# A change to a kernel

A Trainium2 kernel in raw Bass. Each change is traced through the code before it is run; then its result is given, and at the end why.

## The inputs

From the reference program:

~~~python
D_MODEL = 1024
BATCH = 1
SEQ = 512
DEPTH = 1
DEC_BATCH = 1
DEC_SEQ = 32
PAST_LEN = 256
CHUNK = 64
EPS = 1e-6
MLA_HEADS = 8
Q_LORA = 256
KV_LORA = 128
NOPE_DIM = 64
ROPE_DIM = 32
V_DIM = 64
ROPE_THETA = 10000.0
QBLK = 128
GLA_HEADS = 4
GLA_DK = 128
GLA_DV = 256
GATE_RANK = 16
GATE_TEMP = 16.0
GLA_BLOCK = 16
N_GROUPS = 4
EXPERTS_PER_GROUP = 8
N_EXPERTS = 32
TOP_K = 2
EXPERT_FF = 512
ROUTE_BLOCK = 128
IN_SPLITS = (Q_LORA, KV_LORA, ROPE_DIM, GLA_HEADS * GLA_DK, GLA_HEADS * GLA_DK, GLA_HEADS * GLA_DV, GATE_RANK, GLA_HEADS * GLA_DV, D_MODEL, D_MODEL)
IN_COLS = Q_LORA + KV_LORA + ROPE_DIM + 2 * GLA_HEADS * GLA_DK + 2 * GLA_HEADS * GLA_DV + GATE_RANK + 2 * D_MODEL
kernel_name = "streaming_mla_gla_hier_moe"
~~~

## The kernel

This version passes the check below. Parts that the changes do not touch are left out, as marked.

~~~python
from contextlib import ExitStack
import numpy as np
import concourse.bass as bass
from concourse import mybir
ALU = mybir.AluOpType
ACT = mybir.ActivationFunctionType
AX = mybir.AxisListType
F32 = mybir.dt.float32
F32R = mybir.dt.float32r
BF16 = mybir.dt.bfloat16
U32 = mybir.dt.uint32
I32 = mybir.dt.int32
P = 128
D = 1024
SEQ, DEC, PAST = 512, 32, 256
TOK = SEQ + DEC
HALF = TOK // 2
NT = 5
# ... lines 19 to 21 left out
HEADS, Q_LORA, KV_LORA, NOPE, ROPE, VD = 8, 256, 128, 64, 32, 64
QK = NOPE + ROPE
ATT_SCALE = float(1.0 / np.sqrt(QK))
GH, DK, DV, RANK = 4, 128, 256, 16
# ... lines 26 to 30 left out
NBLK = NE + NOVER
PAIRS = NE // 2
NSETS = 3
# ... lines 34 to 44 left out
CONST_AT = {}
# ... lines 46 to 52 left out
def shape_constants():
    c = np.zeros((P, NCONST), np.float32)
    def put(name, a):
        at, n = CONST_AT[name]
# ... lines 57 to 72 left out
    put("base", np.arange(NE) * float(SLOTS))
    put("steps", np.arange(1, 9) * float(SLOTS))
# ... lines 75 to 80 left out
    put("blk_start", np.arange(1, NBLK) * float(SLOTS))
    put("tok_p", (r[:, None] + 1) * valid)
    put("tok_i", np.arange(NT) * float(P) * valid)
    put("half", (r[:, None] >= SLOTS) - 4.0)
    return c
EARLY_GR = 4
# ... lines 87 to 101 stand in the diff
WT = weight_tiles()
# ... lines 103 to 123 stand in the diff
LAST_OUT = {}
for _o, (_k, _j, _w) in enumerate(OUT):
    if _w is not None:
# ... lines 127 to 133 stand in the diff
    return DEC, SEQ, SEQ, PAST + DEC
def split_columns(n):
    return 4 * P if WT[n][0] == "wa" else D
class Steps:
    def __init__(self, eng, sem):
        self.eng, self.sem, self.n = eng, sem, 0
# ... lines 140 to 144 left out
def hT_high(nc, act, i, hTf_ready, hT_hi, hT_f, hT_hi_ready):
    act.wait_ge(hTf_ready, i + 1)
    nc.scalar.copy(hT_hi[:, :, i * P:i * P + ROWS[i]], hT_f[i][:, :, 0:ROWS[i]]).then_inc(hT_hi_ready, 1)
# ... lines 148 to 162 left out
def _build(nc, t, ctx):
    def sem(name):
        return ctx.enter_context(nc.semaphore(name))
    def flat(name):
        return t[name].rearrange("a b c -> (a b) c")
    BASE = 16512
    class Region:
        def __init__(self, at):
            self.at = at
        def __call__(self, name, shape, dt=F32, after=None):
            n = 1
            for s in shape[1:]:
                n *= s
            size = n * mybir.dt.size(dt)
            h = nc.alloc_sbuf_tensor_at(name, shape, dt, offset=self.at)
            self.at += (size + 31) // 32 * 32
            return h
    R = Region(BASE)
    X = R("x_rows", [P, NT, D])
    cst = R("cst", [P, NCONST])
    mean256 = R("mean256", [P, P])
    mean128 = R("mean128", [P, P])
    ones = R("ones", [P, P])
    eps_col = R("eps_col", [P, 1])
    qlow = R("qlow", [1, P], BF16)
    khigh = R("khigh", [1, P], BF16)
    g_mix = R("g_mix", [P, KD])
    g_q = R("g_q", [P, 2])
    g_kv = R("g_kv", [P, 1])
# ... lines 192 to 197 stand in the diff
    w_g2 = R("w_g2", [RANK + 1, GH * DK])
    st_x = R("st_x", [P, 6, NT])
    meta = R("meta", [1, NOVER + 1], I32)
    G1 = R("gather_at", [P, NBLK])
    S1 = R("scatter_at", [P, NBLK])
    gidx = R("gidx", [P, 1], U32)
    sidx = [R(f"sidx{n}", [P, 1], U32) for n in range(2)]
    gate = R("gate", [P, 2, NT])
    RING = R.at
    raw = [R(f"raw{n}", [P, D]) for n in range(NRAW)]
    whi = [R(f"whi{n}", [P, D], F32R) for n in range(NHIGH)]
    wlo = [R(f"wlo{n}", [P, D], F32R) for n in range(NSPLIT)]
    HT = R.at
    hT_hi = R("hT_hi", [P, KD, TOK], F32R)
    hT_lo = R("hT_lo", [P, KD, TOK], F32R)
    ARENA = R.at
    LAST = 229344
    A = Region(ARENA)
    oa_hi = A("oa_hi", [P, 4, TOK], F32R)
    oa_lo = A("oa_lo", [P, 4, TOK], F32R)
    glr = A("glr", [RANK + 1, TOK])
    AFTER_OA = A.at
    w_kv = A("w_kv", [P, D])
    ckvA = A("ckvA", [P, KEYS])
    kpeA = A("kpeA", [P, KEYS])
    VALUES = A.at
    V = A("V", [P, 7, HEADS * VD])
# ... lines 225 to 234 stand in the diff
    kr = A("kr", [P, TOK])
# ... lines 236 to 241 stand in the diff
    cqs = Q_("cqs", [P, 2, TOK])
    rq = Q_("rq", [P, TOK])
    S_ = Region(SM)
# ... lines 245 to 284 stand in the diff
    E_ = Region(YT)
# ... lines 286 to 292 stand in the diff
    K_ = Region(RING)
    xsb = K_("xsb", [P, D])
# ... lines 295 to 298 left out
    W_ = Region(K_.at)
    parts = [W_(f"we{n}", [P, 4096]) for n in range(3 * NSETS)]
    we = [parts[1:4], parts[4:7], [parts[0], parts[7], parts[8]]]
    PART = 16384
    assert K_.at + PART >= HT and K_.at + 6 * PART <= YT and K_.at + 7 * PART <= MG and W_.at >= F_.at
    RT = W_.at
    M_ = Region(RING + 4096)
# ... lines 306 to 313 left out
    vacant = M_("vacant", [P, NBLK])
    assert M_.at <= K_.at
    Z_ = Region(K_.at + PART)
    zc = [Z_(f"zc{n}", [P, 2, D]) for n in range(NT)]
    zo = [Z_(f"zo{n}", [P, D]) for n in range(NT)]
    def con(name, rows=P):
        at, n = CONST_AT[name]
        return cst[0:rows, at:at + n]
    proj = ctx.enter_context(nc.psum_tensor("proj", [P, 2, 2, 512], F32))
    bank = ctx.enter_context(nc.psum_tensor("bank", [P, 4, 512], F32))
    rows = nc.dram_tensor("token_rows", (TOK, D), F32, kind="Internal").ap()
    ys = nc.dram_tensor("expert_out", (4 * TOK, FF), F32, kind="Internal").ap()
# ... lines 326 to 334 left out
    proj_read = [sem(f"proj_read{n}") for n in range(2)]
# ... lines 336 to 354 left out
    proj_done = sem("proj_done")
# ... lines 356 to 360 left out
    q_ready = sem("q_ready")
    cache_T = sem("cache_T")
# ... lines 363 to 392 left out
    S_ready = sem("S_ready")
# ... lines 394 to 399 left out
    mg_ready = sem("mg_ready")
# ... lines 401 to 446 left out
    y_ready = sem("y_ready")
    y_last = sem("y_last")
# ... lines 449 to 454 stand in the diff
    consts_set = sem("consts_set")
    act_seq, dve_seq = sem("act_seq"), sem("dve_seq")
    def chunk_views(L, c):
# ... lines 458 to 460 left out
        def part(at, n):
            return ex[:, at:at + n]
        late = exq[c % 2]
        return (part(0, n0).rearrange("p (h s l) -> p h s l", h=GH, s=ns),
                part(n0, n1).rearrange("p (h s l) -> p h s l", h=GH, s=ns),
                part(n0 + n1, n1).rearrange("p (h l) -> p h l", h=GH),
                late[:, 0:n1].rearrange("p (h l) -> p h l", h=GH),
                late[:, GH * P:GH * P + GH].rearrange("p (h l) -> p h l", h=GH))
    T_ = Region(RT)
# ... lines 470 to 492 left out
    def _(sp):
        def weight_source(n):
            kind, j = WT[n]
            dst = raw[n % NRAW]
# ... lines 497 to 514 left out
        def load_weights(n):
            if n >= NRAW:
                sp.wait_ge(w_split, n - NRAW + 1)
            for dst, src in weight_source(n):
                sp.dma_start(dst, src).then_inc(w_loaded[n % NRAW], 16)
# ... lines 520 to 531 left out
        for part in range(2):
            sp.dma_start(w_kv[:, part * FF:(part + 1) * FF].rearrange("p (h c) -> p h c", c=NOPE),
                         w_ukv.rearrange("p (h t c) -> p t h c", t=2, c=NOPE)[:, part]).then_inc(kv_loaded, 16)
        sp.dma_start(caches[:, 0, :, :], t["cache_ckv"].rearrange("a b (c p) d -> p (a b c) d", p=P)).then_inc(caches_loaded, 16)
# ... lines 536 to 549 stand in the diff
                sp.dma_start(t["krope_prompt"].rearrange("a b (c p) d -> p (a b c) d", p=P), kbuf[:, 0:4, :]).then_inc(lat_stored, 16)
# ... lines 551 to 564 stand in the diff
            src = w[e:e + 1] if isinstance(e, int) else w[bass.ds(e, 1)]
            sp.dma_start(we[s][part][:, :], src.rearrange("o p n -> (o p) n")).then_inc(we_loaded[s][part], 16)
        sp.wait_ge(proj_done, OUT_INDEX["wb", 7] + 1)
# ... lines 568 to 573 stand in the diff
            sp.wait_ge(h2_ready, i + 1)
            sp.dma_start(rows[i * P:i * P + ROWS[i], :], h2[0:ROWS[i], i, :]).then_inc(rows_stored, 16)
# ... lines 576 to 596 left out
        with sp.If(n_more > 0):
            with sp.Fori(0, NOVER) as b:
                with sp.If(b < n_more):
                    e = sp.value_load(meta[0:1, bass.ds(b, 1)], min_val=0, max_val=NE - 1)
                    sp.wait_ge(more_free, b + 1)
                    for part in range(3):
                        w = (w_eg, w_eu, w_ed)[part]
                        sp.dma_start(we[0][part][:, :], w[bass.ds(e, 1)].rearrange("o p n -> (o p) n")).then_inc(more_w, 16)
# ... lines 605 to 609 left out
        for i in range(NT):
# ... lines 611 to 614 left out
            dst = flat("y_prompt")[i * P:(i + 1) * P, :] if i < 4 else flat("y_sample")
            sp.dma_start(dst, zo[i][0:ROWS[i], :]).then_inc(y_stored, 16)
        sp.wait_ge(y_stored, 16 * NT)
        sp.wait_ge(S_stored, 32)
        sp.wait_ge(lat_stored, 64)
    @block.gpsimd
    def _(pool):
        def split(n):
            c = split_columns(n)
            pool.wait_ge(w_high, n + 1)
            if n >= NSPLIT:
                pool.wait_ge(proj_done, LAST_OUT[n - NSPLIT] + 1)
# ... lines 627 to 632 left out
        def low_output(h):
            two = slice(2 * h, 2 * h + 2)
            pool.wait_ge(ob_high, h + 1)
            nc.gpsimd.tensor_tensor(ob_lo[:, two, :], gqk[:, two, :], ob_hi[:, two, :].bitcast(F32),
                                    ALU.subtract).then_inc(ob_ready, 1)
        def gate_output(h):
# ... lines 639 to 646 stand in the diff
                gate_output(h)
            for h in low_outputs_after.get(WT[n], ()):
# ... lines 649 to 662 left out
        for c in range(2):
            nc.gpsimd.tensor_tensor(q_i[:, c * NT:(c + 1) * NT, :], is_blk[:, c * NT:(c + 1) * NT, :],
                                    con("tok_i").unsqueeze(2).to_broadcast([P, NT, NBLK]), ALU.mult)
# ... lines 666 to 691 left out
                    pool.wait_ge(more_stored, b * 16 + 16)
                    pool.sem_inc(more_free, 1)
# ... lines 694 to 699 stand in the diff
            nc.gpsimd.tensor_tensor(zo[i][0:r, :], zo[i][0:r, :], g_fin[0:r, :], ALU.mult).then_inc(y_ready, 1)
    @block.tensor
    def _(pe):
        ident = con("ident")
        emitted = [0]
        def take(kind, j):
            o = emitted[0]
            assert OUT[o][:2] == (kind, j), (OUT[o], kind, j)
            emitted[0] += 1
            if o >= 2:
                pe.wait_ge(proj_read[o % 2], o // 2)
            return o, o % 2
        def add_x(slot, j):
            for i in range(NT):
                r = ROWS[i]
                for half in range(2):
                    a, b = max(i * P, half * HALF), min(i * P + r, (half + 1) * HALF)
                    if a < b:
# ... lines 718 to 731 stand in the diff
                    pe.wait_ge(ob_ready, k // 2 + 1)
                at = (k * 4 + j % 4) * P if kind == "uq" else k * P
                for half in range(2):
                    mm = pe.matmul(proj[:, slot, half, 0:HALF], w[:, at:at + P], r[:, k, half * HALF:(half + 1) * HALF],
# ... lines 736 to 742 stand in the diff
            pe.wait_ge(xn_ready, i + 1)
            if i >= 2:
                pe.wait_ge(hTf_ready, i - 1)
            for k in range(KD):
                at = (k % 4) * P
                mm = pe.transpose(bank[:, 2 * (i % 2) + k // 4, at:at + r], xn[i % 2][0:r, k * P:(k + 1) * P], ident[0:r, 0:r])
            mm.then_inc(xT_ready, 1)
        pe.wait_ge(hT_ready, NT)
        product("cq", 0)
        product("cq", 1)
        product("kv", 0)
        product("kr", 0)
        product("gr", 0)
        pe.wait_ge(consts_set, 1)
        pe.wait_ge(hTf_ready, NT)
        pe.wait_ge(proj_read[1], OUT_INDEX["cq", 1] // 2 + 1)
        pe.wait_ge(proj_read[0], OUT_INDEX["cq", 0] // 2 + 1)
# ... lines 760 to 764 left out
        pe.wait_ge(proj_read[0], OUT_INDEX["kv", 0] // 2 + 1)
# ... lines 766 to 774 left out
        mm.then_inc(cache_T, 1)
# ... lines 776 to 783 left out
        pe.transpose(bank[0:DEC, 2, 256:256 + ROPE], kpeA[64:96, SEQ + PAST:KEYS], ident[64:96, 64:96]).then_inc(out_T, 1)
# ... lines 785 to 790 left out
        for b in range(7):
            o, slot = take("V", b)
            r = P if b < 6 else DEC
            pe.matmul(proj[0:r, slot, 0, :], ckvA[:, b * P:b * P + r], w_kv[:, FF:2 * FF], start=True, stop=True)\
                .then_inc(proj_done, 1)
        def keys(hp):
            o, slot = take("K", hp)
            for half in range(2):
                mm = pe.matmul(proj[:, slot, half, 0:KEYS // 2], w_kv[:, hp * P:(hp + 1) * P],
                               ckvA[:, half * (KEYS // 2):(half + 1) * (KEYS // 2)], start=True, stop=True)
            mm.then_inc(proj_done, 1)
        def scores(u):
            hp, i, a = UNITS[u]
            h = 2 * hp + a
            r, q0, k0, n = unit_shape(i)
            if i == 0 and a == 0:
                ko = OUT_INDEX["K", hp]
                pe.wait_ge(proj_read[ko % 2], ko // 2 + 1)
                pe.wait_ge(q_ready, h + 2)
# ... lines 810 to 821 left out
        def turn_probs(u):
            hp, i, a = UNITS[u]
# ... lines 824 to 830 left out
        def pv(u):
            hp, i, a = UNITS[u]
            h = 2 * hp + a
# ... lines 834 to 839 left out
            for b, kr_, vb in blocks:
                mm = pe.matmul(bank[64 * a:64 * a + 64, 3, 0:r],
                               V[0:kr_, vb, h * VD:(h + 1) * VD], probT[u % 2][0:kr_, b * r:(b + 1) * r],
                               start=(b == 0), stop=(b == len(blocks) - 1))
            mm.then_inc(pv_done, 1)
        keys(0)
        keys(1)
        NU = len(UNITS)
# ... lines 848 to 864 stand in the diff
            if c == 4:
                pe.wait_ge(gate_abs, 1)
# ... lines 867 to 871 left out
        def decays(c):
# ... lines 873 to 877 left out
            for h in range(GH):
                mm = pe.matmul(bank[:, cum_bank(c), h * P:h * P + L], la[0:L, c, h * DK:(h + 1) * DK], con("tri16")[0:L, 0:L],
                               start=True, stop=True)
            mm.then_inc(cum_done, 1)
        def turn_values(j):
            o = OUT_INDEX["gv", j]
            pe.wait_ge(proj_read[o % 2], o // 2 + 1)
# ... lines 885 to 900 left out
        for c in range(NT):
# ... lines 902 to 918 left out
            if c >= 1:
                pe.wait_ge(attT_copied, c)
# ... lines 921 to 928 stand in the diff
            if c == 4:
                pe.wait_ge(state_loaded, 16)
                state = S_smp
            elif c:
                pe.wait_ge(S_ready, c)
                state = S_st
            for n in range(8):
                h = n // 2
                out = proj[:, slot, n // 4, (n % 4) * P:(n % 4) * P + L]
# ... lines 938 to 940 left out
            mm.then_inc(proj_done, 1)
            o, slot = take("st", c)
            pe.wait_ge(kdT_copied, c + 1)
            for h in range(GH):
                mm = pe.matmul(proj[:, slot, h // 2, (h % 2) * DV:(h % 2 + 1) * DV], kdT[0:L, h, :],
                               vtok[0:L, c, h * DV:(h + 1) * DV], start=True, stop=True)
            mm.then_inc(proj_done, 1)
        def o_mean(h):
            o, slot = take("om", h)
            pe.wait_ge(osq_ready, h + 1)
            for half in range(2):
                for j in range(2):
# ... lines 953 to 971 stand in the diff
            pe.wait_ge(x_loaded[i], 32)
        pe.wait_ge(w_rt_ready, 1)
# ... lines 974 to 980 left out
        for j in range(8):
            product("wo", j)
# ... lines 983 to 985 left out
        def x2_rows(i):
# ... lines 987 to 991 left out
            else:
                _, slot = take("x2", i)
# ... lines 994 to 1013 left out
        at = bank[:, 3, 0:NBLK]
# ... lines 1015 to 1020 left out
        pe.wait_ge(proj_read[0], len([o for o in range(len(OUT)) if o % 2 == 0]))
        pe.wait_ge(proj_read[1], len([o for o in range(len(OUT)) if o % 2 == 1]))
# ... lines 1023 to 1042 left out
        def pair(it, m):
# ... lines 1044 to 1048 left out
            for s in range(2):
                u = 2 * m + s
                w = we[u % NSETS]
                for part in range(2):
                    pe.wait_ge(we_loaded[u % NSETS][part], it * 32 + 16 * (u // NSETS) + 16)
# ... lines 1054 to 1082 left out
    def _(act):
        step = Steps(act, act_seq)
        need = [0] * NRAW
        def high(n):
# ... lines 1087 to 1089 left out
            nc.scalar.copy(whi[n % NHIGH][:, 0:c], raw[n % NRAW][:, 0:c]).then_inc(w_high, 1)
        def out_of(kind, j):
            o = OUT_INDEX[kind, j]
            act.wait_ge(proj_done, o + 1)
            w = OUT[o][2]
            if w is not None and LAST_OUT[w] == o and w + NHIGH < len(WT):
                high(w + NHIGH)
            return o, proj[:, o % 2, :, 0:HALF]
        def halves(ap):
            return ap.rearrange("p (a b) -> p a b", a=2)
        def root_mean_square(junk, src, out, done):
            step(nc.scalar.activation(junk, src, ACT.Square, accum_out=out))
            step.settle()
            nc.scalar.activation(out, out, ACT.Sqrt, scale=1.0 / D, bias=eps_col[0:out.shape[0], :]).then_inc(done, 1)
# ... lines 1104 to 1116 left out
        def output_gate(j):
            o, ps = out_of("gr", j)
            nc.scalar.activation(halves(grs[:, j, :]), ps, ACT.Silu).then_inc(proj_read[o % 2], 1)
        for j in range(2):
            o, ps = out_of("cq", j)
            nc.scalar.copy(halves(cq[:, j, :]), ps)
            nc.scalar.activation(halves(cqs[:, j, :]), ps, ACT.Square).then_inc(proj_read[o % 2], 1)
        o, ps = out_of("kv", 0)
        nc.scalar.copy(halves(kvr[:, :]), ps)
        nc.scalar.activation(halves(kvs[:, :]), ps, ACT.Square).then_inc(proj_read[o % 2], 1)
        o, ps = out_of("kr", 0)
        act.wait_ge(consts_set, 1)
        nc.scalar.copy(halves(kr[:, :]), ps)
        nc.scalar.copy(halves(glr[0:RANK, :]), ps[0:RANK]).then_inc(proj_read[o % 2], 1)
        act.wait_ge(xn_ready, NT)
        output_gate(0)
        for n, root in enumerate((rq, rk)):
            act.wait_ge(lat_mean, n + 1)
            nc.scalar.activation(halves(root[:, :]), bank[:, 2 * n:2 * n + 2, 0:HALF], ACT.Sqrt, bias=eps_col[:, :]).then_inc(lat_rms, 1)
        for j in range(1, EARLY_GR):
            output_gate(j)
        for h in range(HEADS):
            o, ps = out_of("uq", h)
            nc.scalar.mul(halves(qT[:, h, :]), ps, -ATT_SCALE).then_inc(proj_read[o % 2], 1)
        for b in range(7):
            o, _ = out_of("V", b)
            r = P if b < 6 else DEC
            nc.scalar.copy(V[0:r, b, :], proj[0:r, o % 2, 0, :]).then_inc(proj_read[o % 2], 1)
        def keys(hp):
            o, _ = out_of("K", hp)
            if hp >= 2:
                act.wait_ge(scores_ready, 10 * (hp - 1))
            if hp == 0:
                act.wait_ge(cqn_ready, 1)
            for a in range(2):
                last = nc.scalar.copy(kcat[hp % 2][0:NOPE, a, :].rearrange("p (c k) -> p c k", c=2),
                                      proj[64 * a:64 * a + 64, o % 2, :, 0:KEYS // 2])
            last.then_inc(proj_read[o % 2], 1)
        keys(0)
        keys(1)
        def exps(u):
            hp, i, a = UNITS[u]
# ... lines 1159 to 1164 left out
        def copy_turned(u):
            _, i, _ = UNITS[u]
# ... lines 1167 to 1169 left out
                act.wait_ge(pv_done, u - 1)
            if i < 4:
                nc.scalar.copy(probT[u % 2][:, 0:n], bank[:, 2, 0:n]).then_inc(probT_copied, 1)
# ... lines 1173 to 1195 stand in the diff
            nc.scalar.activation(la[0:L, c, :], bank[0:L, c % 4, :], ACT.Abs).then_inc(gate_abs, 1)
        act.wait_ge(gate_abs, NT)
        for func, scale, bias in ((ACT.Exp, -1.0, 0.0), (ACT.Ln, 1.0, 1.0)):
# ... lines 1199 to 1202 left out
        def copy_decays(c):
# ... lines 1204 to 1209 left out
            nc.scalar.copy(bS[:, :, 0:L], bank[:, cum_bank(c), :].rearrange("p (h l) -> p h l", h=GH)[:, :, 0:L]).then_inc(bS_ready, 1)
        def exponentials(c):
# ... lines 1212 to 1215 left out
            if c >= 2:
                act.wait_ge(S_ready, c - 1)
# ... lines 1218 to 1221 left out
        for j in range(8):
            o, ps = out_of("gv", j)
            if j >= 2:
                act.wait_ge(gvT_done, j - 1)
            nc.scalar.copy(halves(gvT[j % 2][:, :]), ps).then_inc(proj_read[o % 2], 1)
            if j == EARLY_CUM:
# ... lines 1228 to 1233 stand in the diff
                copy_decays(c + 1)
            act.wait_ge(kdT_done, c + 1)
            if c:
                act.wait_ge(proj_done, OUT_INDEX["st", c - 1] + 1)
            nc.scalar.copy(kdT[0:L, :, :], bank[0:L, 3, :].rearrange("p (h l) -> p h l", h=GH)).then_inc(kdT_copied, 1)
            act.wait_ge(attT_done, c + 1)
            nc.scalar.copy(attT[0:L, :, 0:L], bank[0:L, 2, :].rearrange("p (h l) -> p h l", h=GH)[:, :, 0:L])\
# ... lines 1241 to 1248 stand in the diff
        def o_squares(h):
            if h >= 2:
                act.wait_ge(proj_done, OUT_INDEX["om", h - 2] + 1)
            nc.scalar.activation(osq[h % 2][:, :, :], gqk[:, 2 * h:2 * h + 2, :], ACT.Square).then_inc(osq_ready, 1)
        def o_root(h):
            o, ps = out_of("om", h)
            if h >= 2:
                act.wait_ge(og_ready, h - 1)
            nc.scalar.activation(halves(ors[h % 2][:, :]), ps, ACT.Sqrt, bias=eps_col[:, :]).then_inc(proj_read[o % 2], 1)
# ... lines 1258 to 1289 stand in the diff
            out_of("wb", j)
        for j in range(8):
            o, ps = out_of("wo", j)
            nc.scalar.copy(halves(yT[:, j, :]), ps).then_inc(x2T_read, 1)
            act.wait_ge(x2T_read, j + 1)
            act.sem_inc(proj_read[o % 2], 1)
        act.wait_ge(logits_done, 1)
        nc.scalar.copy(halves(lgT[:, :]), bank[0:64, 2:4, 0:HALF]).then_inc(lgT_copied, 1)
# ... lines 1298 to 1304 left out
        nc.scalar.activation(st_x[:, 1, :], st_x[:, 1, :], ACT.Sqrt, scale=1.0 / D, bias=eps_col[:, :]).then_inc(x2_rms, 1)
        act.wait_ge(x2_inv, 1)
        for i in range(NT):
            r = ROWS[i]
            act.wait_ge(x2_ready, i + 1)
            nc.scalar.mul(h2[0:r, i, :], X[0:r, i, :], st_x[0:r, 4, i:i + 1]).then_inc(h2_ready, 1)
# ... lines 1311 to 1314 left out
        def pair(it, m):
            for s in range(2):
                act.wait_ge(up_done, it * (2 * NSETS) + 2 * m + s + 1)
                nc.scalar.activation(hg[0:SLOTS, s, :], proj[0:SLOTS, s, 0, :], ACT.Silu).then_inc(silu_done, 1)
# ... lines 1319 to 1322 left out
        with act.If(n_more > 0):
            with act.Fori(0, NOVER) as b:
                with act.If(b < n_more):
                    act.wait_ge(more_up, b + 1)
                    nc.scalar.activation(hg[0:SLOTS, 0, :], proj[0:SLOTS, 0, 0, :], ACT.Silu).then_inc(more_silu, 1)
        def last_scale(i):
            r = ROWS[i]
            act.wait_ge(comb_inv, i + 1)
            nc.scalar.mul(zo[i][0:r, :], X[0:r, i, :], st_x[0:r, 5, i:i + 1]).then_inc(y_scaled, 1)
# ... lines 1332 to 1338 left out
    def _(dve):
        step = Steps(dve, dve_seq)
        v = nc.vector
        def out_of(kind, j):
            o = OUT_INDEX[kind, j]
            dve.wait_ge(proj_done, o + 1)
            return o, proj[:, o % 2, :, 0:HALF]
        def halves(ap):
            return ap.rearrange("p (a b) -> p a b", a=2)
# ... lines 1348 to 1394 left out
        for dst, c0, n in ((0, 0, SEQ), (SEQ + PAST, SEQ, DEC)):
# ... lines 1396 to 1399 left out
        dve.wait_ge(proj_read[o % 2], o // 2 + 1)
# ... lines 1401 to 1412 left out
        dve.wait_ge(cache_T, 1)
# ... lines 1414 to 1419 left out
        v.tensor_copy(kbuf[0:DEC, 4, :], bank[0:DEC, 2, 256:256 + ROPE]).then_inc(out_copied, 1)
# ... lines 1421 to 1426 left out
        for h in range(HEADS):
            o = OUT_INDEX["uq", h]
            dve.wait_ge(proj_read[o % 2], o // 2 + 1)
            rotate(qT[:, h, :], ((qT[64:96, h, :], 0, TOK),), q_ready)
        def maximum(u):
            hp, i, a = UNITS[u]
# ... lines 1433 to 1435 left out
        def normalise(u):
            hp, i, a = UNITS[u]
# ... lines 1438 to 1443 left out
        def copy_out(w):
            hp, i, _ = UNITS[2 * w]
# ... lines 1446 to 1450 left out
            v.tensor_tensor(oa_lo[:, hp, q0:q0 + r], src, oa_hi[:, hp, q0:q0 + r].bitcast(F32), ALU.subtract).then_inc(oa_done, 1)
# ... lines 1452 to 1467 left out
        def exponents(c):
# ... lines 1469 to 1484 left out
            v.tensor_tensor(exKd, b[:, :, L - 1:L].to_broadcast([P, GH, L]), b, ALU.subtract).then_inc(ex_arg, 1)
# ... lines 1486 to 1506 left out
        def new_state(c):
            _, _, _, _, exD = chunk_views(ROWS[c], c)
            o, _ = out_of("st", c)
            new = proj[:, o % 2, :, :].rearrange("p a (n v) -> p (a n) v", v=DV)
            state = S_smp if c == 4 else S_st
            if c == 0:
                step(v.tensor_copy(state[:, :, :], new))
            else:
                if c == 4:
                    dve.wait_ge(state_loaded, 16)
                for h in range(GH):
                    step(v.scalar_tensor_tensor(state[:, h, :], state[:, h, :], exD[:, h, :], new[:, h, :], ALU.mult, ALU.add))
# ... lines 1519 to 1527 stand in the diff
            if c:
                dve.wait_ge(attT_done, c)
            v.tensor_tensor(att[0:L, :, 0:L], bank[0:L, 1, :].rearrange("p (h l) -> p h l", h=GH)[:, :, 0:L],
# ... lines 1531 to 1536 stand in the diff
            o = OUT_INDEX["om", h]
            r2 = ors[h % 2]
            dve.wait_ge(proj_read[o % 2], o // 2 + 1)
            inverse(r2[:, :], r2[:, :])
            dve.wait_ge(og_gated, h + 1)
            og = gqk[:, 2 * h:2 * h + 2, :]
# ... lines 1543 to 1567 stand in the diff
            v.tensor_tensor(mg_lo[:, j, :], mtmp[:, :], mg_hi[:, j, :].bitcast(F32), ALU.subtract).then_inc(mg_ready, 1)
            dve.wait_ge(mg_ready, j + 1)
        dve.wait_ge(proj_done, OUT_INDEX["wo", 7] + 1)
        step(v.memset(LG[:, :, :], 0.0))
        for i in range(NT):
# ... lines 1573 to 1575 left out
            if i not in (0, 3):
                dve.wait_ge(x2_ready, i + 1)
                dve.sem_inc(proj_read[OUT_INDEX["x2", i] % 2], 1)
# ... lines 1579 to 1583 left out
        for r, a, b in ((P, 0, 4), (DEC, 4, 5)):
            step(v.tensor_tensor(LG[0:r, a:b, :], raw_logits[0:r, a:b], st_x[0:r, 4, a:b].unsqueeze(2).to_broadcast([r, b - a, GROUPS + NE]),
# ... lines 1586 to 1732 left out
        def combine(i):
# ... lines 1734 to 1736 left out
            step(v.scalar_tensor_tensor(xi, zc[i][0:r, 0, :], gate[0:r, 0, i:i + 1], xi, ALU.mult, ALU.add))
            step.settle()
            v.scalar_tensor_tensor(xi, zc[i][0:r, 1, :], gate[0:r, 1, i:i + 1], xi, ALU.mult, ALU.add).then_inc(comb_done, 1)
        combine(0)
        for i in range(NT):
            if i + 1 < NT:
                combine(i + 1)
            dve.wait_ge(comb_rms, i + 1)
# ... lines 1745 to 1750 stand in the diff
       "w_branch_a", "w_branch_b", "w_out", "w_router_group", "b_router_group", "w_router_expert",
       "b_router_expert", "w_exp_gate", "w_exp_up", "w_exp_down", "g_norm_final"]
OUTS = [("y_prompt", (1, SEQ, D)), ("y_sample", (1, DEC, D)), ("ckv_prompt", (1, 1, SEQ, KV_LORA)),
        ("krope_prompt", (1, 1, SEQ, ROPE)), ("gla_prompt", (1, 1, GH, DK, DV)), ("ckv_sample", (1, 1, DEC, KV_LORA)),
        ("krope_sample", (1, 1, DEC, ROPE)), ("gla_sample", (1, 1, GH, DK, DV))]
def kernel(**inputs):
# ... lines 1757 to 1765 left out
    t = {n: nc.dram_tensor(f"in_{n}", a.shape, mybir.dt.from_np(a.dtype), kind="ExternalInput").ap() for n, a in arrays.items()}
    for n, shape in OUTS:
        t[n] = nc.dram_tensor(f"out_{n}", shape, F32, kind="ExternalOutput").ap()
# ... lines 1769 to 1771 left out
~~~

## The check

Each version is built for the chip and then run in the instruction-level simulator with its race detector on. The run must end, and the outputs must be finite and agree with the reference within bounds. A version can fail by a data race, a semaphore race, a deadlock, NaN or inf, wrong values, a read of memory that it has not written, or a refusal by the build. The simulator fills memory that was never written with NaN and refuses most reads of bytes that still belong to an earlier tile.

## Change 1, to the kernel above

~~~diff
--- before.py
+++ after.py
@@ -87,15 +87,23 @@
 EARLY_CUM = 4
 def cum_bank(c):
     return 0 if c else 2 + EARLY_CUM % 2
+ATT_FILL = [("gr", j) for j in range(EARLY_GR, 8)] + [("gq", j) for j in range(4)] + [("gk", j) for j in range(4)]
+PARTS = 3
+def fill_part(u):
+    p = u - 1
+    if 0 <= p < PARTS * len(ATT_FILL):
+        return (*ATT_FILL[p // PARTS], p % PARTS)
+    return None
+CHUNK_FILL = {0: [("ga", 0)], 1: [("wa", 0), ("ga", 1)], 2: [("wa", 1), ("ga", 2)], 3: [("wa", 2), ("ga", 3)]}
+EARLY_A = 6
 def weight_tiles():
     t = [("cq", 0), ("cq", 1), ("kv", 0), ("kr", 0)] + [("gr", j) for j in range(EARLY_GR)] + [("uq", 0), ("uq", 1)]
-    t += [("gq", j) for j in range(4)] + [("gk", j) for j in range(4)] + [("gv", j) for j in range(8)]
-    t += [("gr", j) for j in range(EARLY_GR, 8)]
-    for j in (0, 1):
+    t += ATT_FILL + [("gv", j) for j in range(8)]
+    for j in range(EARLY_A):
         t += [("ga", j), ("wa", j)]
-    for j in (0, 1):
+    for j in range(EARLY_A):
         t += [("gb", j), ("wb", j)]
-    for j in range(2, 8):
+    for j in range(EARLY_A, 8):
         t += [("ga", j), ("wa", j), ("gb", j), ("wb", j)]
     t += [("wo", j) for j in range(8)]
     return t
@@ -103,21 +111,28 @@
 WT_INDEX = {w: n for n, w in enumerate(WT)}
 NRAW, NHIGH, NSPLIT = 3, 3, 2
 NPAIR = HEADS // 2
+UNITS = [(hp, i, a) for hp in range(HEADS // 2) for i in range(NT) for a in range(2)]
+KEYS_AT = {10: 2, 22: 3}
 def outputs():
     o = []
     for n, (k, j) in enumerate(WT):
-        if (k == "gr" and j >= EARLY_GR) or (k, j) in (("ga", 0), ("wa", 0)):
+        if (k, j) in ATT_FILL or k in ("ga", "wa") and j < EARLY_A - 1:
             continue
         o += [(k, 4 * j + m, n) for m in range(4)] if k == "uq" else [(k, j, n)]
         if (k, j) == ("uq", 1):
-            o += [("V", b, None) for b in range(7)] + [("K", hp, None) for hp in range(NPAIR)]
+            o += [("V", b, None) for b in range(7)] + [("K", hp, None) for hp in range(2)]
+            for u in range(len(UNITS)):
+                if u in KEYS_AT:
+                    o.append(("K", KEYS_AT[u], None))
+                part = fill_part(u)
+                if part and part[2] == 0:
+                    o.append((*part[:2], WT_INDEX[part[:2]]))
         if (k, j) == ("gv", 7):
             for c in range(NT):
-                if c < 4:
-                    o.append(("gr", EARLY_GR + c, WT_INDEX["gr", EARLY_GR + c]))
+                o += [(*w, WT_INDEX[w]) for w in CHUNK_FILL.get(c, ())]
                 o += [("og", c, None), ("st", c, None)]
-            o += [("ga", 0, WT_INDEX["ga", 0]), ("om", 0, None), ("om", 1, None), ("wa", 0, WT_INDEX["wa", 0]),
-                  ("om", 2, None), ("om", 3, None)]
+            o += [("wa", 3, WT_INDEX["wa", 3]), ("ga", 4, WT_INDEX["ga", 4]), ("om", 0, None), ("om", 1, None),
+                  ("wa", 4, WT_INDEX["wa", 4]), ("om", 2, None), ("om", 3, None)]
     return o + [("x2", i, None) for i in (1, 2, 4)]
 OUT = outputs()
 OUT_INDEX = {(k, j): n for n, (k, j, _) in enumerate(OUT)}
@@ -127,7 +142,6 @@
         LAST_OUT[_w] = _o
 def n_loads(w):
     return {"kr": 4, "uq": 6}.get(w[0], 1)
-UNITS = [(hp, i, a) for hp in range(HEADS // 2) for i in range(NT) for a in range(2)]
 def unit_shape(i):
     if i < 4:
         return P, i * P, 0, P * (i + 1)
@@ -192,6 +206,7 @@
     g_gla = R("g_gla", [P, 2])
     g_ffn = R("g_ffn", [P, KD])
     g_rows = R("g_rows", [P, KD])
+    G_FIN = R.at
     g_fin = R("g_fin", [P, D])
     w_rt = R("w_rt", [P, KD, 64])
     b_rt = R("b_rt", [P, GROUPS + NE])
@@ -225,10 +240,6 @@
     qT = A("qT", [P, HEADS, TOK])
     KC = A.at
     kcat = [A(f"kcat{n}", [P, 2, KEYS]) for n in range(2)]
-    rtmp = A("rtmp", [P, 2, TOK])
-    caches = A("caches", [P, 2, 2, P])
-    obuf = A("obuf", [P, NT, KV_LORA])
-    kbuf = A("kbuf", [P, NT, ROPE])
     SM = A.at
     cqn_hi = A("cqn_hi", [P, 2, TOK], F32R)
     cqn_lo = A("cqn_lo", [P, 2, TOK], F32R)
@@ -236,6 +247,11 @@
     kvr = A("kvr", [P, TOK])
     kvs = A("kvs", [P, TOK])
     rk = A("rk", [P, TOK])
+    rtmp = A("rtmp", [P, 2, TOK])
+    caches = A("caches", [P, 2, 2, P])
+    obuf = A("obuf", [P, NT, KV_LORA])
+    kbuf = A("kbuf", [P, NT, ROPE])
+    GQK = LAST - 4096 - 8 * TOK * 4
     assert A.at <= LAST - 4096, A.at
     Q_ = Region(KC)
     cq = Q_("cq", [P, 2, TOK])
@@ -245,40 +261,44 @@
     prob = [S_(f"prob{n}", [P, SEQ]) for n in range(3)]
     probT = [S_(f"probT{n}", [P, SEQ]) for n in range(2)]
     stat = S_("stat", [P, 4, len(UNITS)])
+    assert S_.at <= GQK, (S_.at, GQK)
     A0 = Region(VALUES)
     xn = [A0(f"xn{n}", [P, D]) for n in range(2)]
     hT_f = [A0(f"hT_f{n}", [P, KD, P]) for n in range(NT)]
     squares = A0("squares", [P, D])
+    gqk = nc.alloc_sbuf_tensor_at("gqk", [P, 2 * GH, TOK], F32, offset=GQK)
     G = Region(AFTER_OA)
-    OG = G.at
-    gqk = G("gqk", [P, 2 * GH, TOK])
-    AFTER_OG = G.at
     gvT = [G(f"gvT{n}", [P, TOK]) for n in range(2)]
     vtok = G("vtok", [P, NT, GH * DV])
     la = G("la", [P, NT, GH * DK])
     GS = G.at
-    S_st = G("S_st", [P, GH, DV])
     bS = G("bS", [P, GH, P])
     ex = G("ex", [P, GH * 4 * P + 2 * GH * P])
     exq = [G(f"exq{n}", [P, GH * P + GH]) for n in range(2)]
     att = G("att", [P, GH, P])
     kdT = G("kdT", [P, GH, P])
     attT = G("attT", [P, GH, P])
-    assert G.at <= LAST - 4096, G.at
+    AFTER_G = G.at
+    sg0 = G("sg0", [P, TOK])
+    S_st = G("S_st", [P, GH, DV])
+    assert G.at <= GQK, (G.at, GQK)
     S_smp = nc.alloc_sbuf_tensor_at("S_smp", [P, GH, DV], F32, offset=LAST - 4096)
     grs = nc.alloc_sbuf_tensor_at("grs", [P, 8, TOK], F32, offset=BASE)
     G2 = Region(GS)
     lmin = G2("lmin", [P, NT, GH * DK])
-    N_ = Region(AFTER_OG)
-    ob_lo = nc.alloc_sbuf_tensor_at("ob_lo", [P, 8, TOK], F32R, offset=OG)
+    N_ = Region(AFTER_OA)
+    ob_lo = N_("ob_lo", [P, 8, TOK], F32R)
     ob_hi = N_("ob_hi", [P, 8, TOK], F32R)
-    sg = [N_(f"sg{n}", [P, TOK]) for n in range(2)]
+    sg = [sg0, N_("sg1", [P, TOK])]
     mtmp = N_("mtmp", [P, TOK])
-    msum = N_("msum", [P, TOK])
+    late_sums = [N_(f"msum{n}", [P, TOK]) for n in (3, 4, 5)]
+    MG0 = N_.at
     osq = [N_(f"osq{n}", [P, 2, TOK]) for n in range(2)]
-    MG0 = N_.at
-    assert N_.at <= GS
-    ors = [nc.alloc_sbuf_tensor_at(f"ors{n}", [P, TOK], F32, offset=at) for n, at in enumerate((BASE + 8 * TOK * 4, AFTER_OA - TOK * 4))]
+    ors = [N_(f"ors{n}", [P, TOK]) for n in range(2)]
+    assert N_.at <= AFTER_G, (N_.at, AFTER_G)
+    early_sums = [nc.alloc_sbuf_tensor_at(f"msum{n}", [P, TOK], F32, offset=at)
+                  for n, at in enumerate((BASE + 8 * TOK * 4, G_FIN, AFTER_OA - TOK * 4))]
+    msum = early_sums + late_sums + late_sums[0:2]
     MG = (LAST - 2 * 8 * TOK * 4) // 32 * 32
     YT = MG - 8 * TOK * 4
     assert MG >= MG0
@@ -286,7 +306,6 @@
     yT = E_("yT", [P, 8, TOK])
     mg_hi = E_("mg_hi", [P, 8, TOK], F32R)
     mg_lo = E_("mg_lo", [P, 8, TOK], F32R)
-    msum1 = nc.alloc_sbuf_tensor_at("msum1", [P, TOK], F32, offset=E_.at - TOK * 4)
     F_ = Region(MG)
     h2 = F_("h2", [P, NT, D])
     lgT = F_("lgT", [64, TOK])
@@ -449,6 +468,7 @@
     lat_stored = sem("lat_stored")
     const_loaded = sem("const_loaded")
     sides_loaded = sem("sides_loaded")
+    g_fin_loaded = sem("g_fin_loaded")
     kv_loaded = sem("kv_loaded")
     caches_loaded = sem("caches_loaded")
     state_loaded = sem("state_loaded")
@@ -536,14 +556,13 @@
         sp.dma_start(caches[:, 1, :, 64:96], t["cache_krope"].rearrange("a b (c p) d -> p (a b c) d", p=P)).then_inc(caches_loaded, 16)
         sp.dma_start(w_g2[0:RANK, :], flat("w_gate2")).then_inc(sides_loaded, 16)
         sp.dma_start(w_g2[RANK:RANK + 1, :], t["b_gate2"]).then_inc(sides_loaded, 16)
-        sp.dma_start(g_fin[:, :], t["g_norm_final"].rearrange("(a d) -> a d", a=1).to_broadcast([P, D])).then_inc(sides_loaded, 16)
         sp.dma_start(b_rt[:, 0:GROUPS], t["b_router_group"].to_broadcast([P, GROUPS])).then_inc(sides_loaded, 16)
         sp.dma_start(b_rt[:, GROUPS:], t["b_router_expert"].to_broadcast([P, NE])).then_inc(sides_loaded, 16)
         sp.dma_start(w_rt[:, :, 0:GROUPS], flat("w_router_group").rearrange("(k p) c -> p k c", p=P)).then_inc(sides_loaded, 16)
         sp.dma_start(w_rt[:, :, GROUPS:GROUPS + NE], flat("w_router_expert").rearrange("(k p) c -> p k c", p=P)).then_inc(sides_loaded, 16)
         for n in range(NRAW, len(WT)):
             load_weights(n)
-            if n == WT_INDEX["gq", 2]:
+            if n == WT_INDEX["gr", EARLY_GR]:
                 sp.wait_ge(out_copied, 1)
                 sp.dma_start(t["ckv_prompt"].rearrange("a b (c p) d -> p (a b c) d", p=P), obuf[:, 0:4, :]).then_inc(lat_stored, 16)
                 sp.dma_start(t["ckv_sample"].rearrange("a b p d -> (a b p) d"), obuf[0:DEC, 4, :]).then_inc(lat_stored, 16)
@@ -551,14 +570,15 @@
                 sp.dma_start(t["krope_sample"].rearrange("a b p d -> (a b p) d"), kbuf[0:DEC, 4, :]).then_inc(lat_stored, 16)
             if n == WT_INDEX["gv", 5]:
                 sp.dma_start(S_smp[:, :, :], t["state_gla"].rearrange("a b h p v -> p (a b h) v")).then_inc(state_loaded, 16)
-            if n == WT_INDEX["ga", 1]:
+            if n == WT_INDEX["ga", 5]:
                 sp.wait_ge(S_ready, 4)
                 sp.dma_start(t["gla_prompt"].rearrange("a b h p v -> p (a b h) v"), S_st[:, :, :]).then_inc(S_stored, 16)
                 sp.wait_ge(S_ready, 5)
                 sp.dma_start(t["gla_sample"].rearrange("a b h p v -> p (a b h) v"), S_smp[:, :, :]).then_inc(S_stored, 16)
-            if 0 <= n - WT_INDEX["ga", 3] < NT:
-                i = n - WT_INDEX["ga", 3]
+            if 0 <= n - WT_INDEX["ga", 6] < NT:
+                i = n - WT_INDEX["ga", 6]
                 sp.wait_ge(ob_ready, GH)
+                sp.wait_ge(mg_ready, 1)
                 sp.dma_start(X[0:ROWS[i], i, :], x_src(i)).then_inc(x_loaded[i], 16)
         def load_expert(s, part, e):
             w = (w_eg, w_eu, w_ed)[part]
@@ -568,6 +588,7 @@
         sp.wait_ge(mg_ready, 8)
         for s, part in ((0, 0), (0, 1), (0, 2), (1, 0), (1, 1)):
             load_expert(s, part, s)
+        sp.dma_start(g_fin[:, :], t["g_norm_final"].rearrange("(a d) -> a d", a=1).to_broadcast([P, D])).then_inc(g_fin_loaded, 16)
         sp.wait_ge(proj_done, OUT_INDEX["wo", 7] + 1)
         load_expert(2, 0, 2)
         for i in range(NT):
@@ -639,8 +660,8 @@
             two = slice(2 * h, 2 * h + 2)
             pool.wait_ge(osq_ready, h + 1)
             nc.gpsimd.tensor_tensor(gqk[:, two, :], gqk[:, two, :], grs[:, two, :], ALU.mult).then_inc(og_gated, 1)
-        gates_after = {("wa", 0): (0, 1), ("ga", 1): (2, 3)}
-        low_outputs_after = {("ga", 1): (0,), ("wa", 1): (1,), ("gb", 0): (2,), ("wb", 0): (3,)}
+        gates_after = {("wa", 4): (0, 1), ("ga", 5): (2, 3)}
+        low_outputs_after = {("ga", 5): (0,), ("wa", 5): (1,), ("gb", 0): (2,), ("wb", 0): (3,)}
         for n in range(len(WT)):
             split(n)
             for h in gates_after.get(WT[n], ()):
@@ -694,6 +715,7 @@
         for s in range(2):
             pool.wait_ge(ys_stored[s], 16 * PAIRS)
         pool.sem_inc(all_stored, 1)
+        pool.wait_ge(g_fin_loaded, 16)
         for i in range(NT - 1):
             r = ROWS[i]
             pool.wait_ge(y_scaled, i + 1)
@@ -718,14 +740,18 @@
                         pe.matmul(proj[:, slot, half, a - half * HALF:b - half * HALF], X[0:r, i, j * P:(j + 1) * P],
                                   ident[0:r, a - i * P:b - i * P], start=False, stop=False)
         def product(kind, j):
-            o, slot = take(kind, j)
+            taken = take(kind, j)
+            product_part(kind, j, taken, 0, 1)
+        def product_part(kind, j, taken, part, parts):
+            o, slot = taken
             n = OUT[o][2]
             hi, lo = whi[n % NHIGH], wlo[n % NSPLIT]
             nk, rhi, rlo = {"uq": (2, cqn_hi, cqn_lo), "wa": (4, oa_hi, oa_lo), "wb": (8, ob_hi, ob_lo),
                             "wo": (8, mg_hi, mg_lo)}.get(kind, (KD, hT_hi, hT_lo))
             terms = [(k, w, r) for k in range(nk) for w, r in ((hi, rhi), (hi, rlo), (lo, rhi))]
             pe.wait_ge(w_split, n + 1)
-            for m, (k, w, r) in enumerate(terms):
+            size = len(terms) // parts
+            for m, (k, w, r) in list(enumerate(terms))[part * size:(part + 1) * size]:
                 if (kind, j) == ("wo", 0) and m % 3 == 0:
                     pe.wait_ge(mg_ready, k + 1)
                 if (kind, j) == ("wb", 0) and m % 6 == 0:
@@ -736,7 +762,8 @@
                                    start=(m == 0), stop=(m == len(terms) - 1))
                 if kind == "wo" and m == 0:
                     add_x(slot, j)
-            mm.then_inc(proj_done, 1)
+            if part == parts - 1:
+                mm.then_inc(proj_done, 1)
         pe.wait_ge(const_loaded, 112)
         for i in range(NT):
             r = ROWS[i]
@@ -848,17 +875,19 @@
         for u in range(NU + 3):
             if u < NU:
                 scores(u)
-                if u % 10 == 0 and u // 10 in (1, 2):
-                    keys(u // 10 + 1)
+                if u in KEYS_AT:
+                    keys(KEYS_AT[u])
+            fill = fill_part(u)
+            if fill:
+                kind, j, part = fill
+                if part == 0:
+                    filling = take(kind, j)
+                product_part(kind, j, filling, part, PARTS)
             if 2 <= u < NU + 2:
                 turn_probs(u - 2)
             if u >= 3:
                 pv(u - 3)
-        for j in range(4):
-            product("gq", j)
-        for j in range(4):
-            product("gk", j)
-        pe.wait_ge(sides_loaded, 112)
+        pe.wait_ge(sides_loaded, 96)
         pe.wait_ge(oa_done, 20)
         for c in range(NT):
             L = ROWS[c]
@@ -921,8 +950,8 @@
             for h in range(GH):
                 mm = pe.transpose(bank[0:L, 2, h * P:h * P + L], att[0:L, h, 0:L], ident[0:L, 0:L])
             mm.then_inc(attT_done, 1)
-            if c < 4:
-                product("gr", EARLY_GR + c)
+            for kind, j in CHUNK_FILL.get(c, ()):
+                product(kind, j)
             o, slot = take("og", c)
             pe.wait_ge(attT_copied, c + 1)
             state = None
@@ -953,19 +982,19 @@
                     mm = pe.matmul(proj[:, slot, half, 0:HALF], mean256[:, :], osq[h % 2][:, j, half * HALF:(half + 1) * HALF],
                                    start=(j == 0), stop=(j == 1))
             mm.then_inc(proj_done, 1)
-        product("ga", 0)
+        product("wa", 3)
+        product("ga", 4)
         o_mean(0)
         o_mean(1)
-        product("wa", 0)
+        product("wa", 4)
         o_mean(2)
         o_mean(3)
-        product("ga", 1)
-        product("wa", 1)
-        product("gb", 0)
-        product("wb", 0)
-        product("gb", 1)
-        product("wb", 1)
-        for j in range(2, 8):
+        product("ga", 5)
+        product("wa", 5)
+        for j in range(EARLY_A):
+            product("gb", j)
+            product("wb", j)
+        for j in range(EARLY_A, 8):
             for kind in ("ga", "wa", "gb", "wb"):
                 product(kind, j)
         for i in range(NT):
@@ -1173,23 +1202,35 @@
             else:
                 nc.scalar.copy(probT[u % 2][:, 0:2 * DEC], bank[:, 2, 0:2 * DEC])
                 nc.scalar.copy(probT[u % 2][0:DEC, 2 * DEC:3 * DEC], bank[0:DEC, 2, 2 * DEC:3 * DEC]).then_inc(probT_copied, 1)
+        def evict(kind, j):
+            o, ps = out_of(kind, j)
+            if kind == "gr":
+                nc.scalar.copy(halves(grs[:, j, :]), ps).then_inc(proj_read[o % 2], 1)
+            if kind == "gq":
+                if j == 0:
+                    act.wait_ge(lat_stored, 64)
+                    act.wait_ge(q_ready, HEADS)
+                    act.wait_ge(cache_T, 1)
+                nc.scalar.mul(halves(gqk[:, j, :]), ps, float(DK) ** -0.5).then_inc(proj_read[o % 2], 1)
+            if kind == "gk":
+                nc.scalar.copy(halves(gqk[:, 4 + j, :]), ps).then_inc(proj_read[o % 2], 1)
         NU = len(UNITS)
         for u in range(NU + 2):
             if u < NU:
                 exps(u)
-                if u % 10 == 0 and u // 10 in (1, 2):
-                    keys(u // 10 + 1)
+                if u in KEYS_AT:
+                    keys(KEYS_AT[u])
             if u >= 2:
                 copy_turned(u - 2)
+            fill = fill_part(u)
+            if fill and fill[2] == PARTS - 1:
+                evict(*fill[:2])
         act.wait_ge(pv_done, NU)
         act.wait_ge(oa_done, NU // 2)
-        act.wait_ge(lat_stored, 64)
-        for j in range(4):
-            o, ps = out_of("gq", j)
-            nc.scalar.mul(halves(gqk[:, j, :]), ps, float(DK) ** -0.5).then_inc(proj_read[o % 2], 1)
-        for j in range(4):
-            o, ps = out_of("gk", j)
-            nc.scalar.copy(halves(gqk[:, 4 + j, :]), ps).then_inc(proj_read[o % 2], 1)
+        late = grs[:, EARLY_GR:8, :]
+        o = OUT_INDEX["gr", 7]
+        act.wait_ge(proj_read[o % 2], o // 2 + 1)
+        step(nc.scalar.activation(late, late, ACT.Silu))
         for c in range(NT):
             L = ROWS[c]
             act.wait_ge(gate_min, c + 1)
@@ -1228,6 +1269,12 @@
                 copy_decays(0)
             if j == EARLY_CUM + 1:
                 exponentials(0)
+        def gate_value(n, kind, j):
+            o, ps = out_of(kind, j)
+            if j >= 1:
+                u = OUT_INDEX[("wa", "wb")[n], j - 1]
+                act.wait_ge(proj_read[u % 2], u // 2 + 1)
+            nc.scalar.activation(halves(sg[n][:, :]), ps, ACT.Sigmoid).then_inc(proj_read[o % 2], 1)
         for c in range(NT):
             L = ROWS[c]
             if c + 1 < NT:
@@ -1241,8 +1288,11 @@
                 .then_inc(attT_copied, 1)
             if c + 1 < NT:
                 exponentials(c + 1)
-            if c < 4:
-                output_gate(EARLY_GR + c)
+            for kind, j in CHUNK_FILL.get(c, ()):
+                if kind == "ga":
+                    gate_value(0, "ga", j)
+                else:
+                    out_of("wa", j)
             o, _ = out_of("og", c)
             src = proj[:, o % 2, :, :].rearrange("p a (n l) -> p (a n) l", n=4)[:, :, 0:L]
             nc.scalar.copy(gqk[:, :, c * P:c * P + L], src).then_inc(proj_read[o % 2], 1)
@@ -1258,32 +1308,28 @@
         def o_high(h):
             act.wait_ge(og_ready, h + 1)
             nc.scalar.copy(ob_hi[:, 2 * h:2 * h + 2, :], gqk[:, 2 * h:2 * h + 2, :]).then_inc(ob_high, 1)
-        def gate_value(n, kind, j):
-            o, ps = out_of(kind, j)
-            if j >= 1:
-                u = OUT_INDEX[("wa", "wb")[n], j - 1]
-                act.wait_ge(proj_read[u % 2], u // 2 + 1)
-            nc.scalar.activation(halves(sg[n][:, :]), ps, ACT.Sigmoid).then_inc(proj_read[o % 2], 1)
         ogo = OUT_INDEX["og", 4]
         act.wait_ge(proj_read[ogo % 2], ogo // 2 + 1)
+        out_of("wa", 3)
+        act.wait_ge(S_ready, NT)
         o_squares(0)
         o_squares(1)
-        gate_value(0, "ga", 0)
+        gate_value(0, "ga", 4)
         o_root(0)
         o_squares(2)
         o_root(1)
         o_squares(3)
-        out_of("wa", 0)
+        out_of("wa", 4)
         o_high(0)
         o_root(2)
         o_high(1)
         o_root(3)
-        gate_value(0, "ga", 1)
+        gate_value(0, "ga", 5)
         o_high(2)
-        out_of("wa", 1)
+        out_of("wa", 5)
         o_high(3)
         for j in range(8):
-            if j >= 2:
+            if j >= EARLY_A:
                 gate_value(0, "ga", j)
                 out_of("wa", j)
             gate_value(1, "gb", j)
@@ -1519,9 +1565,16 @@
             step.settle()
             v.nop().then_inc(S_ready, 1)
             dve.sem_inc(proj_read[o % 2], 1)
-        dve.wait_ge(sides_loaded, 112)
+        dve.wait_ge(sides_loaded, 96)
         v.tensor_tensor(w_rt[:, :, :], w_rt[:, :, :], g_ffn[:, :].unsqueeze(2).to_broadcast([P, KD, 64]), ALU.mult)\
             .then_inc(w_rt_ready, 1)
+        def branch(n, j):
+            g = OUT_INDEX[("ga", "gb")[n], j]
+            dve.wait_ge(proj_read[g % 2], g // 2 + 1)
+            o, ps = out_of(("wa", "wb")[n], j)
+            dst = mtmp if n else msum[j]
+            v.tensor_tensor(halves(dst[:, :]), ps, halves(sg[n][:, :]), ALU.mult).then_inc(proj_read[o % 2], 1)
+            dve.wait_ge(proj_read[o % 2], o // 2 + 1)
         for c in range(NT):
             L = ROWS[c]
             dve.wait_ge(att_done, c + 1)
@@ -1531,6 +1584,9 @@
                             con("causal")[0:L, 0:L].unsqueeze(1).to_broadcast([L, GH, L]), ALU.mult).then_inc(att_masked, 1)
             if c + 1 < NT:
                 exponents(c + 1)
+                for kind, j in CHUNK_FILL.get(c, ()):
+                    if kind == "wa":
+                        branch(0, j)
                 decayed(c + 1)
             new_state(c)
         def normed_output(h):
@@ -1543,25 +1599,19 @@
             for n in range(2):
                 last = v.scalar_tensor_tensor(og[:, n, :], og[:, n, :], g_gla[:, n:n + 1], r2[:, :], ALU.mult, ALU.mult)
             last.then_inc(og_ready, 1)
-        def branch(n, j):
-            g = OUT_INDEX[("ga", "gb")[n], j]
-            dve.wait_ge(proj_read[g % 2], g // 2 + 1)
-            o, ps = out_of(("wa", "wb")[n], j)
-            dst = mtmp if n else msum1 if j == 1 else msum
-            v.tensor_tensor(halves(dst[:, :]), ps, halves(sg[n][:, :]), ALU.mult).then_inc(proj_read[o % 2], 1)
-            dve.wait_ge(proj_read[o % 2], o // 2 + 1)
+        branch(0, 3)
         normed_output(0)
-        branch(0, 0)
+        branch(0, 4)
         normed_output(1)
         normed_output(2)
         normed_output(3)
         dve.wait_ge(S_stored, 32)
-        branch(0, 1)
+        branch(0, 5)
         for j in range(8):
-            if j >= 2:
+            if j >= EARLY_A:
                 branch(0, j)
             branch(1, j)
-            step(v.tensor_tensor(mtmp[:, :], mtmp[:, :], (msum1 if j == 1 else msum)[:, :], ALU.add))
+            step(v.tensor_tensor(mtmp[:, :], mtmp[:, :], msum[j][:, :], ALU.add))
             step.settle()
             step(v.tensor_copy(mg_hi[:, j, :], mtmp[:, :]))
             step.settle()
@@ -1745,6 +1795,7 @@
             v.reciprocal(st_x[0:ROWS[i], 5, i:i + 1], st_x[0:ROWS[i], 2, i:i + 1]).then_inc(comb_inv, 1)
         i, r = NT - 1, ROWS[NT - 1]
         dve.wait_ge(comb_inv, NT)
+        dve.wait_ge(g_fin_loaded, 16)
         v.scalar_tensor_tensor(zo[i][0:r, :], X[0:r, i, :], st_x[0:r, 5, i:i + 1], g_fin[0:r, :], ALU.mult, ALU.mult)\
             .then_inc(y_last, 1)
 INS = ["x_prompt", "x_sample", "cache_ckv", "cache_krope", "state_gla", "w_in", "w_uq", "w_ukv", "w_gate2", "b_gate2",
~~~

### Trace

1. Hunks in order.
- 87/103: `ATT_FILL`, `PARTS = 3`, `CHUNK_FILL`, `EARLY_A = 6`; reorders the weight tiles and `OUT`.
- 192: `G_FIN` names the place of `g_fin`.
- 225/236/245: `rtmp`, `caches`, `obuf`, `kbuf` move; `gqk` goes to `GQK`; `G` loses 17408 bytes; `sg0` and `S_st` move behind `AFTER_G`; `N_` now starts at `AFTER_OA`; there are six `msum` buffers.
- 286: `msum1` removed. 449: new semaphore `g_fin_loaded`.
- 536 to 568: SP loses the early `g_fin` load, gains `wait_ge(mg_ready, 1)` before the X reload, and loads `g_fin` after `mg_ready` 8.
- 639/694: Pool placement and a new wait.
- 718 to 953: PE products split in parts and moved.
- 1173 to 1258: ACT `evict`, late Silu, earlier `gate_value`.
- 1519 to 1745: DVE `branch` moved, `msum[j]`, wait on `g_fin_loaded`.

2. Do the parts agree with `OUT`? `fill_part(1)` is ("gr",4,0), `fill_part(3)` is part 2, `fill_part(10)` has p=9, so ("gr",7,0), and `fill_part(36)` is ("gk",3,2). At u=10 and u=22 (p=21) the `K` output comes first and a part 0 follows, in `outputs()` and on PE alike. No `take` falls inside an open product. 24 terms give three parts of 8, with `start` at m=0 and `stop` at m=23. ACT evicts at u=3, 6, ..., 36, below NU=40. `K` 2 needs `scores_ready` 10, and ACT has passed `exps(10)` by then. No cycle appears here.

3. Is `gqk` written over live data? `GQK` = 229344-4096-17408 = 207840. The attention-time occupants are `kvr` through `kbuf`. `evict("gq",0)` waits `lat_stored` 64, `q_ready` 8 and `cache_T` 1. Is 8 all of the rotations? PE's `wait_ge(q_ready, h + 2)` stands under `i == 0 and a == 0`, so it covers both heads of a pair; for h=6 it is 8. The total is HEADS, and `rtmp` is free.

4. `G` offsets from `AFTER_OA`: gvT 0, vtok 4352, la 24832, GS 35072, bS to 37120, ex to 49408, exq to 53568, att to 55616, kdT to 57664, attT to 59712, `sg0` 59712..61888, `S_st` to 65984. `N_`: ob_lo 0, ob_hi 17408, sg1 34816, mtmp 36992, late sums 39168..45696, osq to 54400, ors to 58752. `o_squares` over ex, exq and att follows `out_of("wa", 3)` and `wait_ge(S_ready, NT)`, so PE and DVE reads are over. `branch(0, 3)` into `msum[3]` waits for `wa` 3, behind every chunk product on PE. MATMULs complete in program order, by the Trainium skill's TensorE page, so those reads have ended.

5. Early sums. `msum[0]` at 33920 lies in X row 4; the reload follows `mg_ready` 1, after the only read. `msum[1]` lies in `g_fin`, loaded after `mg_ready` 8. `msum[2]` lies on `glr`, whose gate products precede the chunks. `sides_loaded` loses one DMA: 112 becomes 96. Both readers of `g_fin` wait for its semaphore.

6. Does `sg0` stay clear of `mg_hi`? `E_ = Region(YT)` gives yT 17408 bytes, then `mg_hi` at MG = 229344-34816 = 194528, with tile j at 194528+2176j. `sg0` is at `AFTER_OA`+59712. `AFTER_OA` adds 16512+20480 for X, at least 10912 for small tables, 32768 ring, 34816 hT and 19584 for oa and glr: at least 135072 before `cst`. So `sg0` starts at 194784 or above and lies inside `mg_hi`, its top bounded by `G.at <= GQK`. `assert MG >= MG0` does not see it, since `MG0` is taken before osq and `sg0` is not in `N_`.

7. Is `sg0` still used once `mg_hi` is being filled? The first six `ga` gates are consumed by `branch(0, 5)`, before DVE's final loop. But ACT's loop has `if j >= EARLY_A: gate_value(0, "ga", j)` for 6 and 7. Those Sigmoid writes land on tiles that DVE made earlier by `v.tensor_copy(mg_hi[:, j, :], mtmp[:, :])`, which PE reads only in `wo`. Nothing rewrites them. The damage is certain in every schedule.

8. Which tiles, and are the writes ordered? `cst` is partly unseen. The upper bound from the `G` assert is `AFTER_OA` <= 207840-65984 = 141856, putting `sg0` at 201568..203744. Tile 3 is 201056..203232, tile 4 is 203232..205408. At that limit `sg0` covers most of tile 3 and the first 512 bytes of tile 4. A plausible `cst` (three 128-column matrices, two 544-column rotation tables, the small rows) is about 1570 columns, or 6304 bytes padded; with 48 blocks `AFTER_OA` then comes to about 141856. This is an estimate, not printed. Tile 4 is touched for `AFTER_OA` above 141344.

9. Order for tile 4. ACT's `gate_value(0,"ga",6)` waits `proj_done` of `ga` 6 and `proj_read` of `wa` 5. On PE, `take` of `ga` 6 waits for the read of `gb` 5, and `wb` 5 for the read of `wb` 4. ACT's `gb` 5 gate also waits for `wb` 4. So DVE is known only to have done `branch(1, 4)`. The copy into `mg_hi[:, 4, :]` comes after that, and the next DVE `proj_read` signal, `wb` 5's read, is not waited for. SP's wait is only `mg_ready` 1. Thus ACT's write of `sg0` and DVE's write of tile 4 are unordered. Tile 3's write precedes `branch(1, 4)`, so it is ordered and simply overwritten.

10. Remaining places. SP's `mg_ready` 1 wait comes after loading `ga` 6, and `wb` 0's weights are loaded before it, so no deadlock follows. `S_st` and `S_smp` under the merge tiles are covered by `dve.wait_ge(S_stored, 32)`. `gqk` under `mg_lo` is covered because `wb` 0 waits `ob_ready`.

11. Weighing. The clobbering of `mg_hi` by `sg0` is certain and gives finite wrong values at least. With the space as tight as the new asserts suggest, the overlap reaches tile 4, where two engines write unordered; the race detector would meet that during the run, before outputs are compared. A data race is the likelier first failure, wrong values second, and a failed space assert is a smaller possibility.

Verdict before the run: it fails with a data race (chance of passing: 4 in 100).

### Result

The version read memory that it had not written, or went out of bounds.

~~~text
RuntimeError: Attempt to read data for sbuf tensor mg_hi_154 (id: 111) accessed memory that's potentially conflicting with
  - sg0_134 (line 191, 
~~~

## Trying a fix

Steps 6 and 7 found this: the message's refused `mg_hi_154` read meets bytes of `sg0_134`, rewritten by the late `ga` gates; its tail after "line 191" is cut. Gates 6 and 7 need space below `MG`; `MG0`, dead `osq[0]` space, fits, while another `N_` tile likely exceeds `AFTER_G`.

~~~diff
--- before.py
+++ after.py
@@ -294,4 +294,6 @@
     late_sums = [N_(f"msum{n}", [P, TOK]) for n in (3, 4, 5)]
     MG0 = N_.at
+    sg_late = nc.alloc_sbuf_tensor_at("sg_late", [P, TOK], F32, offset=MG0)
+    sg_of = [[sg[0]] * EARLY_A + [sg_late] * (8 - EARLY_A), [sg[1]] * 8]
     osq = [N_(f"osq{n}", [P, 2, TOK]) for n in range(2)]
     ors = [N_(f"ors{n}", [P, TOK]) for n in range(2)]
@@ -302,5 +304,5 @@
     MG = (LAST - 2 * 8 * TOK * 4) // 32 * 32
     YT = MG - 8 * TOK * 4
-    assert MG >= MG0
+    assert MG >= MG0 + TOK * 4
     E_ = Region(YT)
     yT = E_("yT", [P, 8, TOK])
@@ -1275,5 +1277,5 @@
                 u = OUT_INDEX[("wa", "wb")[n], j - 1]
                 act.wait_ge(proj_read[u % 2], u // 2 + 1)
-            nc.scalar.activation(halves(sg[n][:, :]), ps, ACT.Sigmoid).then_inc(proj_read[o % 2], 1)
+            nc.scalar.activation(halves(sg_of[n][j][:, :]), ps, ACT.Sigmoid).then_inc(proj_read[o % 2], 1)
         for c in range(NT):
             L = ROWS[c]
@@ -1574,5 +1576,5 @@
             o, ps = out_of(("wa", "wb")[n], j)
             dst = mtmp if n else msum[j]
-            v.tensor_tensor(halves(dst[:, :]), ps, halves(sg[n][:, :]), ALU.mult).then_inc(proj_read[o % 2], 1)
+            v.tensor_tensor(halves(dst[:, :]), ps, halves(sg_of[n][j][:, :]), ALU.mult).then_inc(proj_read[o % 2], 1)
             dve.wait_ge(proj_read[o % 2], o // 2 + 1)
         for c in range(NT):
~~~

Gates 6 and 7 now write `sg_late`, and `sg0` has no use after `branch(0, 5)`, before the first `mg_hi` copy. ACT waits for `ga` 6, which PE issues after its last `osq[0]` read. `sg_late` ends at `AFTER_OA` + 47872, at most 189728, below `MG` 194528. `yT` reaches it only after `mg_ready` 8. A later fault in the moved `g_fin` load or in left-out lines remains a small risk. Chance of passing: 88 in 100.

The patched version passed the check.

The run confirms that moving gates 6 and 7 off `sg0` cures the fault; the patched version was not run on a chip. It gives up no overlap and no part of the change. The cause's "likely exceeds `AFTER_G`" is certain: 58752 + 2176 = 60928 against 59712. The tightened `assert MG >= MG0 + TOK * 4` was not tested alone. The printed lines show no other place to mend.

## Why change 1 failed

The check's own rule decides: most reads of bytes that still belong to an earlier tile are refused, and the message names `mg_hi` as the tensor read and `sg0` as the conflicting one. The refused read is likely PE's in `wo`. In the earlier passing kernel `sg` lay in `N_` before `MG0`, so `assert MG >= MG0` covered it. A chip would be harmed: the addresses are fixed, and `wo` would multiply gate values.

The trace in hindsight. Step 11 went wrong. Steps 6 and 7 had the cause, yet step 11 said it "gives finite wrong values at least" and that the race detector "would meet that during the run, before outputs are compared". It never weighed the printed rule that the simulator "refuses most reads of bytes that still belong to an earlier tile". A read in `wo` of the overwritten tiles meets that rule on every schedule, also before outputs are compared.

Step 11 also preferred a race that depended on step 8's guessed size of `cst`: tile 4 is touched only for `AFTER_OA` above 141344. The ordering in step 9 holds as far as printed, but whether the tiles touch is not shown, and the reported run did not name a race. The patched version lacks that race: `ga` 6 writes `sg_late`, below `mg_hi`.

The offsets in steps 4, 6 and 8 recount correctly.

To carry over. When a buffer moves into bytes that a later tensor reuses, check each of its writes, including those of the last loop trips, against that tensor's first write and last read. If the old buffer overwrites data still to be read, apply the simulator's ownership rule before weighing a race that needs an unprinted size.
